# A change to a kernel

A Trainium2 kernel in raw Bass. Each change is traced through the code before it is run; then its result is given, and at the end why.

## The inputs

From the reference program:

~~~python
D_MODEL = 1024
BATCH = 1
SEQ = 512
DEPTH = 1
PLE_DIM = 256
HEAD_DIM = 64
MOBA_HEADS = 8
MOBA_BLOCK = 256
MOBA_TOPK = 3
MOBA_Q_CHUNK = 32
NSA_HEADS = 8
NSA_KV_GROUPS = 2
NSA_HPG = NSA_HEADS // NSA_KV_GROUPS
NSA_CMP_LEN = 32
NSA_CMP_STRIDE = 16
NSA_CMP_HIDDEN = 2 * HEAD_DIM
NSA_SEL_BLOCK = 64
NSA_SEL_TOPN = 16
NSA_WINDOW = 512
NSA_Q_CHUNK = 64
WIN_Q_BLOCK = 128
REL_BUCKETS = 32
REL_MAX_DIST = 128
N_ATTN_HEADS = MOBA_HEADS + NSA_HEADS
MOBA_WIDTH = MOBA_HEADS * HEAD_DIM
NSA_WIDTH = NSA_HEADS * HEAD_DIM
NSA_KV_WIDTH = NSA_KV_GROUPS * HEAD_DIM
NSA_GATE_COLS = 3 * NSA_HEADS
MERGE_COLS = 2 * D_MODEL
IN_SIZES = (MOBA_WIDTH, MOBA_WIDTH, MOBA_WIDTH, NSA_WIDTH) + (NSA_KV_WIDTH,) * 6 + (NSA_GATE_COLS, MERGE_COLS)
IN_COLS = 3 * MOBA_WIDTH + NSA_WIDTH + 6 * NSA_KV_WIDTH + NSA_GATE_COLS + MERGE_COLS
D_FF = 128 * (-(-8 * D_MODEL // (3 * 128)))
CONV_W = 3
RMS_EPS = 1e-6
SCALE = HEAD_DIM ** -0.5
kernel_name = 'hybrid_moba_nsa_convffn_ple'
~~~

The reference program's inputs, by name, type and shape:

~~~text
x: float32 [1, 512, 1024]
p: float32 [1, 1, 512, 256]
rel_bias: float32 [16, 32]
attn_norm: float32 [1, 1024]
w_in: float32 [1, 1024, 4888]
moba_q_gain: float32 [1, 64]
moba_k_gain: float32 [1, 64]
nsa_q_gain: float32 [1, 64]
nsa_k_gain: float32 [1, 3, 64]
cmp_pos_k: float32 [1, 32, 64]
cmp_w1_k: float32 [1, 2048, 128]
cmp_w2_k: float32 [1, 128, 64]
cmp_pos_v: float32 [1, 32, 64]
cmp_w1_v: float32 [1, 2048, 128]
cmp_w2_v: float32 [1, 128, 64]
w_br_moba: float32 [1, 512, 1024]
w_br_nsa: float32 [1, 512, 1024]
w_o: float32 [1, 1024, 1024]
ffn_norm: float32 [1, 1024]
w_up: float32 [1, 1024, 5632]
conv_w: float32 [1, 3, 5632]
conv_b: float32 [1, 5632]
w_down: float32 [1, 2816, 1024]
w_ple_gate: float32 [1, 1024, 1024]
w_ple: float32 [1, 256, 1024]
~~~

## The kernel

This version passes the check below. Parts that the changes do not touch are left out, as marked.

~~~python
import itertools
from contextlib import ExitStack
import numpy as np
import concourse.bass as bass
from concourse import mybir
ALU = mybir.AluOpType
ACT = mybir.ActivationFunctionType
F32 = mybir.dt.float32
F32R = mybir.dt.float32r
I32 = mybir.dt.int32
AX = mybir.AxisListType.X
P = 128
S, D, DH = 512, 1024, 64
# ... lines 14 to 52 left out
def layer(nc, A, out):
# ... lines 54 to 121 left out
        w, row, stop = PROJ[t]
# ... lines 123 to 153 left out
    TAIL = [(k, slice(0, S)) for k in range(7)] + [(7, slice(0, 256)), (7, slice(256, 512))]
# ... lines 155 to 165 left out
    w1_d = [A["cmp_w1_k"].rearrange("l (c p) h -> p (l c) h", p=P), A["cmp_w1_v"].rearrange("l (c p) h -> p (l c) h", p=P)]
# ... lines 167 to 170 left out
    with ExitStack() as ctx:
        def sem(n):
            return ctx.enter_context(nc.semaphore(n))
        R = ctx.enter_context(nc.sbuf_tensor("split_arena", [P, 16384], F32R))
        F = ctx.enter_context(nc.sbuf_tensor("plain_arena", [P, 14272], F32))
# ... lines 176 to 179 left out
        PS = ctx.enter_context(nc.psum_tensor("banks", [P, 8, 512], F32))
        def r3(o, a, b, arena=R):
            return arena[:, o:o + a * b].rearrange("p (a b) -> p a b", a=a)
        def f3(o, a, b):
            return F[:, o:o + a * b].rearrange("p (a b) -> p a b", a=a)
# ... lines 185 to 189 left out
        V = AF[:, 8192:10240].rearrange("p (s t c) -> p s t c", s=4, t=NT)
        VC = AF[:, 10240:10496].rearrange("p (g c) -> p g c", g=2)
        QQ = [r3(o, 2, S, AR) for o in (0, 1024, 2048)]
        Kh = AR[:, 3072:5120].rearrange("p (s e q) -> p s e q", s=2, e=2)
        Kl = AR[:, 5120:7168].rearrange("p (s e q) -> p s e q", s=2, e=2)
        KC = r3(7168, 2, 64, AR)
        KCh, KCl = KC[:, :, 0:32], KC[:, :, 32:64]
        yTh, yTl = r3(0, KT, S), r3(4096, KT, S)
        h2h, h2l = r3(0, KT, S), r3(4096, KT, S)
        W2h, W2l = r3(8192, RING, 512), r3(12288, RING, 512)
        mTh, mTl = r3(0, KT, S, L), r3(4096, KT, S, L)
        pTh, pTl = r3(20480, 2, S, L), r3(21504, 2, S, L)
        gTh, gTl = r3(0, NF, S, L), r3(NF * S, NF, S, L)
        raw = f3(0, KT, CW)
        graw = f3(3072, KT, P)
        strip = F[:, 4096:6144].rearrange("p (s e c) -> p s e c", s=2, e=2)
        prob = f3(6144, 4, S)
        xnat = f3(4096, NT, D)
        tcmp = f3(6144, 4, S)
        qkv = f3(8192, NT, CW)
        sq = F[:, 9728:10752].rearrange("p (t c) -> p t c", t=NT)
        qn = F[:, 9728:11776].rearrange("p (t v c) -> p t v c", t=NT, v=4)
# ... lines 212 to 218 stand in the diff
        rows = f3(9216, 3, P)
        ytmp = f3(8192, 7, S)
        raw2 = f3(0, RING, 512)
        x1T = f3(4096, KT, S)
        xs = F[:, 8192:9216]
        gb = f3(9216, 2, S)
        ga = f3(10240, 4, S)
        spare = F[:, 12288:12800]
        sumsq = F[:, 12288:12800]
        xg = F[:, 9216:10240]
        sqt = f3(8192, 4, S)
        rdiag = F[:, 9216:9728]
        rbc = F[:, 9728:10240]
        hst = f3(10240, 2, S)
        ppst = [F[:, o:o + S] for o in (11264, 11776, 8192, 8704)]
        ya, yl = f3(8192, 2, S), f3(10240, 2, S)
        x2n = f3(8192, NT, D)
        thb = f3(4096, 4, S)
        ppb = f3(6144, 4, S)
        ident = F[:, 12800:12928]
        cst = F[:, 12928:13168]
        gsig = F[:, 13168:13264].rearrange("p (t c) -> p t c", t=NT)
# ... lines 241 to 244 left out
        hid = F[:, 13728:13852]
        sqt2 = f3(13728, 2, 256)
        kcn = F[:, 13852:13852 + 256].rearrange("p (g c) -> p g c", g=2)
        w2c = F[:, 14108:14236].rearrange("p (v c) -> p v c", v=2)
        neg8 = st[:, 100:102]
        mneg, rsum = st[:, 0:4], st[:, 4:8]
        rsum_c, mneg_c = st[:, 104:112], st[:, 112:120]
        ssx = st[:, 16:20]
        ss = st[:, 20:36]
        s_k = st[:, 36:38]
        CONVB, POSK, POSV, GQ, CONVW = 16, 60, 76, 92, 98
        x_in = [sem(f"x_in{i}") for i in range(NT)]
        const_in, rbt_in, w2c_in = sem("const_in"), sem("rbt_in"), sem("w2c_in")
        raw0_in = [sem("raw0_in0"), sem("raw0_in1")]
        raw_in = [sem(f"raw_in{k}") for k in range(KT)]
        graw_in = sem("graw_in")
        strip_in = [sem("strip_in0"), sem("strip_in1")]
        skew_out = sem("skew_out")
        w1k_in = sem("w1k_in")
        y_out, g_out = sem("y_out"), sem("g_out")
        y_in = sem("y_in")
        pool_const = sem("pool_const")
        rtab_done = sem("rtab_done")
        x_sq = sem("x_sq")
        h_nat = sem("h_nat")
# ... lines 270 to 275 stand in the diff
        w_hi, w_lo = sem("w_hi"), [sem("w_lo_even"), sem("w_lo_odd")]
        g_hi, g_lo = sem("g_hi"), [sem("g_lo_first"), sem("g_lo_second")]
        w_used, gate_filled = sem("w_used"), sem("gate_filled")
        dup_pool, dup_act = sem("dup_pool"), sem("dup_act")
        qkv_done = sem("qkv_done")
        sq_done, ss_done = sem("sq_done"), sem("ss_done")
        guess_done, root_done = sem("guess_done"), sem("root_done")
        norm_done = sem("norm_done")
        vec_hi, vec_lo = sem("vec_hi"), sem("vec_lo")
        v_done = sem("v_done")
        gate_tanh = sem("gate_tanh")
        gsig_tanh = sem("gsig_tanh")
        tcmp_a, tcmp_b = sem("tcmp_a"), sem("tcmp_b")
        bp_done = sem("bp_done")
        strip_c_clear, strip_c_done, ones_again = sem("strip_c_clear"), sem("strip_c_done"), sem("ones_again")
        vc_done = sem("vc_done")
        hid_done = sem("hid_done")
        kcn_done = sem("kcn_done")
        kc_hi, kc_lo = sem("kc_hi"), sem("kc_lo")
        score, biased, exped = sem("score"), sem("biased"), sem("exped")
        rinv, scaled, scaled_cmp = sem("rinv"), sem("scaled"), sem("scaled_cmp")
        turned, pt_done = sem("turned"), sem("pt_done")
        pv_done = sem("pv_done")
# ... lines 299 to 357 left out
            if n < 4:
                return n % 2, e
            return (n - 4) // 2, (0 if br == "slc" else 1)
        def vslot(n):
            return n if n < 4 else (n - 4) // 2
        def qslot(n):
            return 2 if n == NPAIR - 1 else n % 2
        def vec_groups(w):
            n = w - 1
            if w == 6:
                return [(0, 2, "q", qslot(5), GQ + 2), (2, 4, "q", qslot(7), GQ + 2)]
            if n < 4:
                return [(0, 2, "q", qslot(n), GQ), (2, 4, "k", n % 2, GQ + 1)]
            return [(0, 2, "q", qslot(n), GQ + 2), (2, 3, "k", (n - 4) // 2, GQ + 4), (3, 4, "k", (n - 4) // 2, GQ + 5)]
        def x_again(tt):
            if tt < 2:
                return x1T[:, :, (2 + tt) * P:(3 + tt) * P]
            return (xs if tt == 2 else xg).rearrange("p (k c) -> p k c", k=KT)
        p_nat = x1T[:, :, 3 * P:4 * P]
        def tail_bank(k, cs):
            return k if cs.start == 0 else 0
        def x_bank(tt):
# ... lines 380 to 386 stand in the diff
            return {"cmp": 0, "slc": 1, "win": 2}[br]
        block = ctx.enter_context(nc.Block())
        @block.sync
        def _(sp):
            for tt in range(NT):
                sp.dma_start(xnat[:, tt, :], x_d[tt]).then_inc(x_in[tt], 16)
            def load_unit(w, kts):
                for kt in kts:
                    if w > 0:
                        wait_weights(sp, w - 1, kt)
                    if w <= 4:
                        n = w - 1
                        src = win[kt][:, 0:1536].rearrange("p (a c) -> p a c", a=3)[:, :, n * P:(n + 1) * P]
                        sp.dma_start(raw[:, kt, :].rearrange("p (a c) -> p a c", a=3), src).then_inc(raw_in[kt], 16)
                    else:
                        n = w - 5
                        if w == 6:
                            src = win[kt][:, C_NQ:C_NQ + 512].rearrange("p (a b c) -> p a b c", a=2, b=2)[:, :, 1, :]
                            sp.dma_start(raw[:, kt, 0:2 * P].rearrange("p (a c) -> p a c", a=2), src).then_inc(raw_in[kt], 16)
                        else:
                            sp.dma_start(raw[:, kt, 0:P], win[kt][:, C_NQ + n * P:C_NQ + (n + 1) * P]).then_inc(raw_in[kt], 16)
                            g = n // 2
# ... lines 409 to 419 left out
            def load_gate_weights(j):
                if j > 0:
                    sp.wait_ge(g_lo[0], j)
                    sp.wait_ge(g_lo[1], j)
                sp.dma_start(graw[:, :, :], A["w_in"].rearrange("l (k p) n -> p (l k) n", p=P)[
                    :, :, C_MG + j * P:C_MG + (j + 1) * P]).then_inc(graw_in, 16)
# ... lines 426 to 436 left out
                      (rows[POSV:POSV + 16, 0, :], A["cmp_pos_v"].rearrange("l (r a) c -> (l r) (a c)", a=2)),
                      (rows[:, 1, :], cw[0:P, :]), (rows[0:4, 2, :], cw[P:P + 4, :])]
            for dst, src in blocks:
                sp.dma_start(dst, src).then_inc(const_in, 16)
            def load_chunk(c):
                kind, a, kt = CHUNKS[c]
                if c >= RING:
                    sp.wait_ge(w2_lo, c - RING + 1)
                dst = raw2[:, c % RING, :]
                n0, n1 = a * 512, (a + 1) * 512
                src = {"bra": lambda: brm[kt][:, n0:n1], "brb": lambda: brn[kt][:, n0:n1], "wo": lambda: wo_d[kt][:, n0:n1],
                       "ple": lambda: pl_d[kt][:, n0:n1], "dn": lambda: dn_d[kt][:, n0:n1], "pg": lambda: pg_d[kt][:, n0:n1],
                       "up": lambda: up_d[kt][:, :, a * 256:(a + 1) * 256]}[kind]()
                if kind == "up":
                    dst = dst.rearrange("p (h c) -> p h c", h=2)
                sp.dma_start(dst, src).then_inc(raw2_in[c % RING], 16)
            wk = A["w_in"].rearrange("l (k p) n -> p (l k) n", p=P)
            for half in range(2):
                ks = slice(4 * half, 4 * half + 4)
                sp.dma_start(raw[:, ks, 0:256], wk[:, ks, C_KC:C_KC + 256]).then_inc(raw0_in[half], 16)
                sp.dma_start(raw[:, ks, 256:280], wk[:, ks, C_NG:C_NG + 24]).then_inc(raw0_in[half], 16)
            load_gate_weights(0)
# ... lines 459 to 466 stand in the diff
                width = part.shape[1]
# ... lines 468 to 477 stand in the diff
            load_unit(3, range(KT))
            load_gate_weights(3)
            for t in range(T):
                n, k = STEPS[t]["n"], STEPS[t]["k"]
                if k == 0 and n + 1 < NPAIR:
                    load_strips(n + 1)
                if n == NPAIR - 1 and k == 1:
                    wait_weights(sp, W_UNITS - 1, KT - 2)
                    wait_weights(sp, W_UNITS - 1, KT - 1)
                    for c in range(6):
                        load_chunk(c)
                if k == 4 and n > 0:
                    spill_y(n - 1)
                if n == NPAIR - 1 and k == 5:
                    sp.wait_ge(y_out, 16 * 7)
                    for m in range(7):
                        sp.dma_start(ytmp[:, m, :], y_d[m]).then_inc(y_in, 16)
                if t in SPLIT and SPLIT[t][0] + 1 < W_UNITS:
                    load_unit(SPLIT[t][0] + 1, SPLIT[t][1])
                for j, end in gate_end.items():
                    if t == end + 1:
                        spill_gate(j)
                if t in GSPLIT and GSPLIT[t] + 1 < NGATE:
                    load_gate_weights(GSPLIT[t] + 1)
# ... lines 502 to 517 left out
            sp.wait_ge(turned, T)
# ... lines 519 to 555 left out
            for i, (k, cs) in enumerate(TAIL):
                sp.wait_ge(o_done, i + 1)
                ng, tt = k // 4, k % 4
                part = slice(ng * 512 + cs.start, ng * 512 + cs.stop)
# ... lines 560 to 564 left out
        def _(pool):
            pool.memset(ident, 0.0).then_inc(pool_const, 1)
# ... lines 567 to 569 left out
            pool.affine_select(out=ident, in_=ident, compare_op=ALU.not_equal, fill=1.0, base=0,
# ... lines 571 to 606 left out
            def root(w, half, rounds):
                number = 2 * (w - 2) + half
                c = slice(8 * half, 8 * half + 8)
# ... lines 610 to 621 left out
                        pool.wait_ge(root_done, done + 4)
            pool.wait_ge(h_nat, 2 * NT)
            for kt in range(KT):
                pool.wait_ge(w_hi, kt + 1)
                pool.tensor_tensor(Wl[:, kt, 0:ucols(0)], raw[:, kt, 0:ucols(0)], Wh[:, kt, 0:ucols(0)].bitcast(F32), ALU.subtract).then_inc(w0_lo, 1)
            split_gate(0)
            pool.wait_ge(rbt_in, 16)
            pool.wait_ge(pool_const, 8)
            for b, (lo, hi) in enumerate(bucket_edges()):
                ins = pool.tensor_scalar(rtab[:, S - hi:S - lo], rbt[:, b:b + 1].broadcast_to([16, hi - lo]), -1.0, None, ALU.mult)
            ins.then_inc(rtab_done, 1)
            pool.wait_ge(cst_done, 1)
            for tt in range(2):
                pool.wait_ge(qkv_done, tt + 1)
                for a in range(2):
                    ins = pool.tensor_copy(qn[:, tt, :, a * DH:(a + 1) * DH], qkv[:, tt, 0:256].rearrange("p (v c) -> p v c", v=4))
            ins.then_inc(dup_pool, 1)
            split_unit(1, range(KT))
            split_gate(1)
            for kv in range(2):
                for g in range(2):
                    pool.wait_ge(tcmp_b, 2 * kv + g + 1)
# ... lines 644 to 650 stand in the diff
                        ins = pool.tensor_tensor(o[:, g, 8 * half:8 * half + 8, :], tk,
                                                 pos.unsqueeze(2).broadcast_to([P, 8, NCMP]), ALU.add)
                ins.then_inc(bp_done, 1)
            split_unit(2, range(KT))
            take_values(1)
            split_gate(2)
            def y_low(m):
                pool.wait_ge(yt_hi, m + 1)
                pool.tensor_tensor(yTl[:, m, :], ytmp[:, m, :], yTh[:, m, :].bitcast(F32), ALU.subtract).then_inc(yt_lo[0], 1)
            for t in range(T + 1):
                if t >= T - 1:
                    y_low(2 * (t - T + 1))
                if t >= 1:
                    scale(t - 1)
                if t == T:
                    break
                if t in SPLIT:
                    split_unit(*SPLIT[t])
                if t in VALUES and VALUES[t] != 6:
                    take_values(VALUES[t])
                if t in ROOT:
                    root(*ROOT[t])
# ... lines 673 to 698 left out
        def _(act):
# ... lines 700 to 707 left out
            def take_proj(w, tt):
                act.wait_ge(proj_filled, 4 * w + tt + 1)
                if w == 1:
                    act.wait_ge(dup_pool, 1)
                    act.wait_ge(dup_act, 1)
                    act.wait_ge(gsig_tanh, 1)
                if w > 1:
                    act.wait_ge(norm_done, 2 if w == 2 else norm_number(w - 1, tt))
                    if w < 7 and tt == 0:
                        act.wait_ge(v_done, w - 1)
                nc.scalar.activation(qkv[:, tt, 0:ucols(w)], PS[:, proj_bank(w, tt), 0:ucols(w)], ACT.Copy).then_inc(qkv_done, 1)
            def w_high(w, kts):
                for kt in kts:
                    wait_unit(act, w, kt)
                    nc.scalar.activation(Wh[:, kt, 0:ucols(w)], raw[:, kt, 0:ucols(w)], ACT.Copy).then_inc(w_hi, 1)
# ... lines 723 to 730 left out
            def squares(w):
                k = nvec(w)
                act.wait_ge(qkv_done, 4 * w + 4)
                act.wait_ge(cmp_hidden, 1)
                nc.scalar.activation(sq[:, :, 0:k * DH], qkv[:, :, 0:k * DH], ACT.Square).then_inc(sq_done, 1)
            def vec_high(x):
# ... lines 737 to 739 left out
                nc.scalar.activation(dst, PS[:, vec_bank(1, x), :], ACT.Copy, scale=cst[:, g:g + 1]).then_inc(vec_hi, 1)
            def tile_high(w, tt):
                n, q = w - 1, slice(P * tt, P * (tt + 1))
# ... lines 743 to 745 left out
                for v0, v1, kind, sl, g in vec_groups(w):
                    dst = QQ[sl][:, :, q] if kind == "q" else Kh[:, sl, v0 - 2:v1 - 2, q]
                    ins = nc.scalar.activation(dst, PS[:, 1, P * v0:P * v1].rearrange("p (v c) -> p v c", v=v1 - v0), ACT.Copy, scale=cst[:, g:g + 1])
# ... lines 749 to 759 left out
            def gather_strip(n):
# ... lines 761 to 765 left out
                for q in range(NT):
                    c0 = P * (NT - 1 - q) + CMP_LEN - 1
                    m = 7 + 8 * q
                    ins = nc.scalar.activation(strip_c[:, q, :, 0:m], strip[:, n % 2, :, c0:c0 + 16 * (m - 1) + 1:16], ACT.Copy)
                ins.then_inc(strip_c_done, 1)
            def take_probs(t):
                s = STEPS[t]
                u, i = s["u"], s["i"]
                act.wait_ge(turned, t + 1)
                if u >= 4:
                    act.wait_ge(pv_done, values_of[u - 4])
                if s["br"] == "cmp":
                    nc.scalar.activation(PT[:, u % 4, 0, :], PS[:, 4 + t % 2, :], ACT.Copy).then_inc(pt_done, 1)
                else:
                    nc.scalar.activation(PT[:, u % 4, 0:i + 1, P * i:P * (i + 1)],
                                         PS[:, 4 + t % 2, 0:P * (i + 1)].rearrange("p (j q) -> p j q", j=i + 1), ACT.Copy).then_inc(pt_done, 1)
            def take_gate(j):
                act.wait_ge(gate_filled, j + 1)
                if j > 0:
                    act.wait_ge(g_out, 16 * j)
                nc.scalar.activation(gstage, PS[:, 7, :], ACT.Tanh, scale=0.5).then_inc(gate_tanh, 1)
            def gate_high(j):
                act.wait_ge(graw_in, 16 * (j + 1))
                act.wait_ge(gate_filled, j - 1)
                nc.scalar.activation(Gh[j % 2], graw, ACT.Copy).then_inc(g_hi, 1)
            def split_chunk(c):
# ... lines 792 to 796 left out
                    act.wait_ge(vec_filled, vec_number(W_UNITS - 1, 3))
                nc.scalar.activation(W2h[:, c % RING, :], raw2[:, c % RING, :], ACT.Copy).then_inc(w2_hi, 1)
            w_high(0, range(KT))
            act.wait_ge(cst_turned, 3)
            nc.scalar.activation(cst[:, 0:CONVW + P + 4], PS[:, 0, 0:CONVW + P + 4], ACT.Copy).then_inc(cst_done, 1)
            act.wait_ge(cst_done, 1)
            for kt in range(KT):
                act.wait_ge(x_turned, kt + 1)
                nc.scalar.activation(hTh[:, kt, :], PS[:, turn_bank(kt), :], ACT.Copy, scale=cst[:, kt:kt + 1]).then_inc(hT_hi, 1)
            for tt in range(NT):
                if tt >= 2:
                    act.wait_ge(proj_filled, tt + 1)
                    for a in range(2):
                        ins = nc.scalar.activation(qn[:, tt, :, a * DH:(a + 1) * DH],
                                                   PS[:, proj_bank(0, tt), 0:256].rearrange("p (v c) -> p v c", v=4), ACT.Copy)
                    if tt == 3:
                        ins.then_inc(dup_act, 1)
                take_proj(0, tt)
            act.wait_ge(qkv_done, 4)
            nc.scalar.activation(gsig, qkv[:, :, 256:280], ACT.Tanh, scale=0.5).then_inc(gsig_tanh, 1)
            for x in range(4):
                act.wait_ge(vec_filled, x + 1)
                nc.scalar.activation(tcmp[0:DH, x, :], PS[0:DH, vec_bank(0, x), :], ACT.Copy).then_inc(tcmp_a, 1)
# ... lines 820 to 832 stand in the diff
                vec_high(2 * tt + 1)
            act.wait_ge(cmp_out, 1)
            vps = PS[0:NCMP, cmp_bank["out"], P:2 * P].rearrange("p (g c) -> p g c", g=2)
            act.wait_ge(pool_const, 8)
            act.wait_ge(kcn_done, 1)
            for e in range(2):
                ins = nc.scalar.activation(VC[32 * e:32 * e + NCMP, :, e * DH:(e + 1) * DH], vps, ACT.Copy)
            ins.then_inc(vc_done, 1)
            act.wait_ge(cmp_turned, 1)
            for g in range(2):
                ins = nc.scalar.activation(KCh[:, g, 0:NCMP], PS[:, cmp_bank["turned"], 32 * g:32 * g + NCMP], ACT.Copy, scale=cst[:, GQ + 3:GQ + 4])
            ins.then_inc(kc_hi, 1)
            take_proj(2, 2)
            for tt in range(3):
                squares_tile(2, tt)
            for t in range(T + LAG):
                n, k, w = (STEPS[t]["n"], STEPS[t]["k"], STEPS[t]["n"] + 2) if t < T else (NPAIR, 0, 0)
                for j, end in gate_end.items():
                    if t == end + 1:
                        take_gate(j)
                for done in proj_end(t):
                    take_proj(*done)
                    squares_tile(*done)
# ... lines 856 to 872 left out
                if T - 2 <= t < T + 2:
                    for m in range(2 * (t - T + 2), min(2 * (t - T + 2) + 2, 7)):
                        nc.scalar.activation(yTh[:, m, :], ytmp[:, m, :], ACT.Copy).then_inc(yt_hi, 1)
                    split_chunk(4 + t - T + 2)
            act.wait_ge(pv_done, values_count[T - 1])
            nc.scalar.activation(yTh[:, 7, :], PS[:, 6, :], ACT.Copy).then_inc(yt_hi, 1)
            def take_x(tt):
                for half in range(2):
                    b = x_bank(tt) + half
                    act.wait_ge(xs_tr, tt + 1)
                    nc.scalar.activation(x1T[:, 4 * half:4 * half + 4, P * tt:P * (tt + 1)],
                                         PS[:, b, :].rearrange("p (k q) -> p k q", k=4), ACT.Copy).then_inc(xT_done, 1)
# ... lines 885 to 899 left out
            def gelu(f):
                act.wait_ge(ya_conv, f + 1)
                nc.scalar.activation(ya[:, f % 2, :], ya[:, f % 2, :], ACT.Gelu_apprx_tanh).then_inc(gelu_done, 1)
            def g_high(f):
# ... lines 904 to 906 left out
                nc.scalar.activation(gTh[:, f, :], ya[:, f % 2, :], ACT.Copy).then_inc(gT_hi, 1)
            def take_pp(k):
# ... lines 909 to 913 left out
                nc.scalar.activation(ppst[k % 4], PS[:, k % 4, :], ACT.Copy, scale=0.5).then_inc(pp_ev, 1)
            for c in range(RING, NC + 10):
# ... lines 916 to 920 left out
                if kind == "brb" and kt == 3:
                    for m in range(4):
                        i = 4 * a + m
                        act.wait_ge(br_sum, i + 1)
                        nc.scalar.activation(mTh[:, i, :], ga[:, m, :], ACT.Copy, scale=0.5).then_inc(mT_hi, 1)
                if kind == "wo" and a == 0 and kt in (3, 6):
                    take_x({3: 2, 6: 3}[kt])
                if kind == "wo" and a == 0 and kt == 4:
                    for k in range(2):
                        act.wait_ge(p_tr, k + 1)
                        nc.scalar.activation(pTh[:, k, :], PS[:, 6 + k, :], ACT.Copy).then_inc(pT_hi, 1)
# ... lines 932 to 941 left out
                if kind == "ple" and (a, kt) == (1, 0):
                    act.wait_ge(bc_mm, 1)
                    nc.scalar.activation(rbc, PS[:, 4, :], ACT.Copy).then_inc(bc_done, 1)
                    for i in range(KT):
                        act.wait_ge(h2_f, i + 1)
                        nc.scalar.activation(h2h[:, i, :], hst[:, i % 2, :], ACT.Copy).then_inc(h2_hi, 1)
# ... lines 948 to 961 left out
                if kind == "dn" and kt == NF - 1:
                    for m in range(4):
                        i = 4 * a + m
                        act.wait_ge(x2_done, i + 1)
                        nc.scalar.activation(h2h[:, i, :], x1T[:, i, :], ACT.Copy).then_inc(x2_hi, 1)
# ... lines 967 to 981 left out
        def _(dve):
# ... lines 983 to 1036 left out
            dve.wait_ge(pool_const, 4)
            for kt in range(KT):
                dve.wait_ge(hT_hi, kt + 1)
                nc.vector.scalar_tensor_tensor(out=hTl[:, kt, :], in0=PS[:, turn_bank(kt), :], scalar=cst[:, kt:kt + 1],
                                               in1=hTh[:, kt, :].bitcast(F32), op0=ALU.mult, op1=ALU.subtract).then_inc(hT_lo, 1)
            for c in (GQ, GQ + 2):
                link(nc.vector.tensor_scalar(cst[:, c:c + 1], cst[:, c:c + 1], -(DH ** -0.5), None, ALU.mult))
            gate_high(0)
            gate_low(0)
            split_unit(1, range(KT))
            for x in range(4):
                dve.wait_ge(tcmp_a, x + 1)
                nc.vector.tensor_copy(tcmp[DH:P, x, 0:S - 1], PS[DH:P, vec_bank(0, x), 1:S]).then_inc(tcmp_b, 1)
            dve.wait_ge(gsig_tanh, 1)
            link(nc.vector.tensor_scalar(gsig, gsig, 0.5, 0.5, ALU.mult, ALU.add))
            nc.vector.memset(gsig[0:CMP_LEN - 1, 0, 0:HN], 0.0)
            gate_high(1)
            gate_low(1)
            def sums(w, tt):
                k, q = nvec(w), (w - 2) * NT + tt
                dve.wait_ge(sq_done, q + 2)
                nc.vector.reduce_sum(ss[:, k * tt:k * (tt + 1)], sqt2[:, q % 2, 0:k * DH].rearrange("p (v c) -> p v c", v=k), AX).then_inc(ss_done, 1)
            def norm_first():
# ... lines 1060 to 1066 stand in the diff
                    v = slice(half, 4, 2)
                    for a in range(2):
                        ins = nc.vector.tensor_tensor(qn[:, :, v, a * DH:(a + 1) * DH], i[:, :, v, :],
                                                      r[:, :, v].unsqueeze(3).broadcast_to([P, NT, 2, DH]), ALU.mult)
                    ins.then_inc(norm_done, 1)
            def guess(w, half):
                c = slice(8 * half, 8 * half + 8)
                dve.wait_ge(ss_done, NT * (w - 2) + 2 * half + 2)
                if w > 2:
                    dve.wait_ge(norm_done, norm_number(w - 1, 2 * half + 1))
                first_guess(rq[:, c], st[:, 40:56][:, c], st[:, 60:76][:, c], ss[:, c], 1.0 / DH, guess_done)
            def normalise(w, tt):
                dve.wait_ge(root_done, 12 * (2 * (w - 2) + tt // 2 + 1))
                y = rq[:, 4 * tt:4 * tt + 4]
                dve.wait_ge(vec_filled, vec_number(w - 1, 3 if w == 2 else tt))
                o = qn[:, tt].rearrange("p v (a c) -> p v a c", a=2)
                i = qkv[:, tt, 0:2 * P].rearrange("p (v c) -> p v c", v=4).unsqueeze(2).broadcast_to([P, 4, 2, DH])
                r = y.unsqueeze(2).unsqueeze(3).broadcast_to([P, 4, 2, DH])
                nc.vector.tensor_tensor(o, i, r, ALU.mult).then_inc(norm_done, 1)
            def vec_low(x):
                dve.wait_ge(vec_hi, x + 1)
                c = column(1, x)
                if c < 2:
# ... lines 1090 to 1094 left out
            def tile_low(w, tt):
                q = slice(P * tt, P * (tt + 1))
# ... lines 1097 to 1104 left out
            def bias(t):
# ... lines 1106 to 1108 left out
                if t >= 4:
                    dve.wait_ge(turned, t - 3)
# ... lines 1111 to 1145 left out
            kps = PS[0:NCMP, cmp_bank["out"], 0:P]
            vps = PS[0:NCMP, cmp_bank["out"], P:2 * P].rearrange("p (g c) -> p g c", g=2)
# ... lines 1148 to 1164 left out
            for g in range(2):
                ins = nc.vector.scalar_tensor_tensor(out=KCl[:, g, 0:NCMP], in0=PS[:, cmp_bank["turned"], 32 * g:32 * g + NCMP], scalar=cst[:, GQ + 3:GQ + 4],
# ... lines 1167 to 1172 left out
            for t in range(T + LAG):
# ... lines 1174 to 1176 left out
                if 1 <= t <= T:
                    invert(t - 1)
                if t < T and STEPS[t]["br"] == "cmp":
                    bias(t)
                for done in proj_end(t):
                    sums(*done)
                if t - 1 in TURN:
                    tile_low(*TURN[t - 1])
                if t in SPLIT:
                    w_low(*SPLIT[t])
                if t in TILE:
                    normalise(*TILE[t])
                if t in GUESS:
                    guess(*GUESS[t])
                if t in GSPLIT:
                    gate_low(GSPLIT[t])
                if T - 1 <= t < T + 2:
                    m = 2 * (t - T + 1) + 1
                    dve.wait_ge(yt_hi, m + 1)
                    nc.vector.tensor_tensor(yTl[:, m, :], ytmp[:, m, :], yTh[:, m, :].bitcast(F32), ALU.subtract).then_inc(yt_lo[1], 1)
                if t < T and n > 0 and k == VLAG - 1:
                    dve.wait_ge(pv_done, values_count[last_t[n - 1]])
# ... lines 1199 to 1205 stand in the diff
            for mg in range(2):
                for m in range(4):
                    dve.wait_ge(chunk_done, cidx[("bra", mg, 3)] + 1)
                    dve.wait_ge(ga_in[m], 16 * (mg + 1))
                    nc.vector.scalar_tensor_tensor(out=ga[:, m, :], in0=ga[:, m, :], scalar=1.0, in1=PS[:, m, :],
                                                   op0=ALU.add, op1=ALU.mult).then_inc(brA_done, 1)
                for m in range(4):
                    i = 4 * mg + m
                    dve.wait_ge(chunk_done, cidx[("brb", mg, 3)] + 1)
                    dve.wait_ge(gb_in[i % 2], 16 * (i // 2 + 1))
                    dve.wait_ge(brA_done, i + 1)
                    nc.vector.scalar_tensor_tensor(out=gb[:, i % 2, :], in0=gb[:, i % 2, :], scalar=1.0, in1=PS[:, 4 + m, :],
                                                   op0=ALU.add, op1=ALU.mult).then_inc(brB_done, 1)
                    dve.wait_ge(brB_done, i + 1)
                    nc.vector.tensor_tensor(ga[:, m, :], ga[:, m, :], gb[:, i % 2, :], ALU.add).then_inc(br_sum, 1)
                for m in range(4):
                    i = 4 * mg + m
                    dve.wait_ge(mT_hi, i + 1)
                    nc.vector.scalar_tensor_tensor(out=mTl[:, i, :], in0=ga[:, m, :], scalar=0.5, in1=mTh[:, i, :].bitcast(F32),
                                                   op0=ALU.mult, op1=ALU.subtract).then_inc(mT_lo, 1)
            for k in range(2):
                dve.wait_ge(pT_hi, k + 1)
# ... lines 1228 to 1242 left out
            for tt in range(NT):
                ins = nc.vector.tensor_scalar(rdiag[:, tt * P:(tt + 1) * P], ident, st[:, 80 + tt:81 + tt], None, ALU.mult)
# ... lines 1245 to 1298 left out
        def _(pe):
# ... lines 1300 to 1303 left out
            def turn_consts():
                pe.wait_ge(const_in, 16 * 11)
                pe.wait_ge(pool_const, 4)
                for k, (o0, nr) in enumerate(((0, CONVW), (CONVW, P), (CONVW + P, 4))):
                    nc.tensor.transpose(PS[:, 0, o0:o0 + nr], rows[0:nr, k, :], ident[0:nr, 0:nr]).then_inc(cst_turned, 1)
            def turn_input(kt):
# ... lines 1310 to 1313 left out
                for tt in range(NT):
                    pe.wait_ge(h_nat, NT * (kt // 4) + tt + 1)
                    ins = nc.tensor.transpose(PS[:, turn_bank(kt), P * tt:P * (tt + 1)], xnat[:, tt, P * kt:P * (kt + 1)], ident)
                ins.then_inc(x_turned, 1)
            def project(w, tt, kts=range(KT)):
# ... lines 1319 to 1325 left out
                for kt in kts:
                    wait_weights(pe, w, kt)
                    pe.wait_ge(hT_lo, kt + 1)
                    t_ = slice(P * tt, P * (tt + 1))
# ... lines 1330 to 1334 left out
            def turn_vector(w, x):
# ... lines 1336 to 1345 left out
                    pe.wait_ge(norm_done, column(w, x) % 2 + 1)
                for tt in range(NT):
                    ins = nc.tensor.transpose(PS[:, vec_bank(w, x), P * tt:P * (tt + 1)], qn[:, tt, column(w, x), :], ident)
                ins.then_inc(vec_filled, 1)
            def turn_tile(w, tt):
                pe.wait_ge(vec_lo, vec_number(w, tt) - 5)
                pe.wait_ge(norm_done, norm_number(w, tt))
                for v in range(4):
                    ins = nc.tensor.transpose(PS[:, 1, P * v:P * (v + 1)], qn[:, tt, v, :], ident)
                ins.then_inc(vec_filled, 1)
            def gate(j, kts=range(KT)):
                if kts[0] == 0:
                    pe.wait_ge(g_lo[0], j + 1)
                    if j:
                        pe.wait_ge(gate_tanh, j)
                    if j == 2:
                        pe.wait_ge(vc_done, 1)
                    if j in (3, 4, 5):
                        pe.wait_ge(qkv_done, 4 * j + 4)
                for kt in kts:
                    if kt == 4:
                        pe.wait_ge(g_lo[1], j + 1)
# ... lines 1368 to 1383 stand in the diff
                pe.wait_ge(gate_tanh, 2)
                for kv in range(2):
                    for g in range(2):
                        o = (2 * kv + g) * DH
                        ins = nc.tensor.matmul(PS[0:NCMP, cmp_bank["out"], o:o + DH], hid[:, 62 * kv + 31 * g:62 * kv + 31 * (g + 1)], w2c[:, kv, :],
                                               start=True, stop=True)
                ins.then_inc(cmp_out, 1)
            def turn_compressed_keys():
                pe.wait_ge(kcn_done, 1)
                for g in range(2):
                    ins = nc.tensor.transpose(PS[:, cmp_bank["turned"], 32 * g:32 * g + NCMP], kcn[0:NCMP, g, :], ident[0:NCMP, 0:NCMP])
                ins.then_inc(cmp_turned, 1)
# ... lines 1396 to 1403 stand in the diff
                    pe.wait_ge(vec_lo, vectors_needed(n, s["k"]))
                o = PS[:, 2 + t % 2, :]
                if s["br"] == "cmp":
                    pe.wait_ge(kc_lo, 1)
                    g = (n - 4) // 2
                    for q in range(NT):
                        for e in range(2):
                            oq = o[:, P * q + 64 * e:P * q + 64 * e + 64]
                            ins = nc.tensor.matmul(oq, QQ[qslot(n)][:, e, P * q:P * (q + 1)], KC[:, g, :], start=True, stop=True)
                else:
                    ks, ke = kslot(n, e, s["br"])
                    nk = P * (i + 1)
                    nc.tensor.matmul(o[:, 0:nk], QQ[qslot(n)][:, e, P * i:P * (i + 1)], Kh[:, ks, ke, 0:nk], start=True, stop=False)
                    ins = nc.tensor.matmul(o[:, 0:nk], QQ[qslot(n)][:, e, P * i:P * (i + 1)], Kl[:, ks, ke, 0:nk], start=False, stop=True)
                ins.then_inc(score, 1)
            def turn_probs(t):
                s = STEPS[t]
                if s["br"] == "cmp":
                    pe.wait_ge(scaled_cmp, cmp_steps(t))
                else:
                    pe.wait_ge(scaled, t + 1 - cmp_steps(t))
                if t == 0:
# ... lines 1426 to 1430 left out
                if s["br"] == "cmp":
                    for q in range(NT):
                        ins = nc.tensor.transpose(PS[:, 4 + t % 2, P * q:P * (q + 1)], prob[:, t % 4, P * q:P * (q + 1)], ident)
                else:
                    for j in range(s["i"] + 1):
                        ins = nc.tensor.transpose(PS[:, 4 + t % 2, P * j:P * (j + 1)], prob[:, t % 4, P * j:P * (j + 1)], ident)
                ins.then_inc(turned, 1)
# ... lines 1438 to 1462 left out
            def project_first():
                pe.wait_ge(cst_done, 1)
                for pair in ((0, 1), (2, 3)):
                    for kt in range(KT):
                        wait_weights(pe, 0, kt)
                        pe.wait_ge(hT_lo, kt + 1)
                        for tt in pair:
                            t_ = slice(P * tt, P * (tt + 1))
                            ins = three(PS[:, proj_bank(0, tt), 0:ucols(0)], hTh[:, kt, t_], hTl[:, kt, t_], Wh[:, kt, 0:ucols(0)], Wl[:, kt, 0:ucols(0)],
                                        kt == 0, kt == KT - 1)
                            if kt == KT - 1:
                                ins.then_inc(proj_filled, 1)
                        if pair[1] == NT - 1 and kt < KT - 1:
                            ins.then_inc(w_used, 1)
            warm(20)
            turn_consts()
            warm(16)
            for kt in range(KT):
                turn_input(kt)
            project_first()
            gate(0)
            for x in range(4):
# ... lines 1485 to 1494 stand in the diff
            turn_vector(1, 1)
            project(2, 1)
            turn_vector(1, 2)
            turn_vector(1, 3)
            turn_compressed_keys()
            project(2, 2)
            for t in range(T):
                if STEPS[t]["k"]:
                    scores(t)
                if t >= LAG:
                    turn_probs(t - LAG)
                if t >= VLAG and STEPS[t - VLAG]["due"]:
                    values(t - VLAG)
                opens = t in PROJ and PROJ[t][1] % KT == 0
                if t in GATE and opens:
                    gate(*GATE[t])
                if t in PROJ:
                    for part in segments(t):
                        project(*part)
                if not STEPS[t]["k"]:
                    scores(t)
                if t in GATE and not opens:
# ... lines 1517 to 1519 left out
            def turn_x(tt):
# ... lines 1521 to 1525 left out
                for kt in range(KT):
                    ins = nc.tensor.transpose(PS[:, b + kt // 4, P * (kt % 4):P * (kt % 4 + 1)], x_again(tt)[:, kt, :], ident)
                ins.then_inc(xs_tr, 1)
            def turn_p():
                pe.wait_ge(p_in, 16 * NT)
                pe.wait_ge(brB_done, 8)
                for k in range(2):
                    for tt in range(NT):
                        ins = nc.tensor.transpose(PS[:, 6 + k, P * tt:P * (tt + 1)], p_nat[:, 2 * tt + k, :], ident)
# ... lines 1535 to 1548 left out
            def turn_x2(half):
                pe.wait_ge(x2_done, 4 * half + 4)
                for tt in range(NT):
                    for kt in range(4):
                        ins = nc.tensor.transpose(PS[:, 4 * half + tt, P * kt:P * (kt + 1)], x1T[:, 4 * half + kt, P * tt:P * (tt + 1)], ident)
                    ins.then_inc(x2_tr, 1)
            for c in range(NC):
# ... lines 1556 to 1643 left out
                for m in (0, 1, 3, 2) if kind == "brb" else range(4):
                    cs = slice(P * m, P * (m + 1))
# ... lines 1646 to 1658 left out
            def last_gate(kt, k, cs):
                w_, t_ = cidx[("pg", 1, kt)] % RING, slice(P * (k - 4), P * (k - 3))
# ... lines 1661 to 1688 left out
~~~

## The check

Each version is built for the chip and then run in the instruction-level simulator with its race detector on. The run must end, and the outputs must be finite and agree with the reference within bounds. A version can fail by a data race, a semaphore race, a deadlock, NaN or inf, wrong values, a read of memory that it has not written, or a refusal by the build. The simulator fills memory that was never written with NaN and refuses most reads of bytes that still belong to an earlier tile.

## Change 1, to the kernel above

~~~diff
--- before.py
+++ after.py
@@ -212,7 +212,8 @@
         bp = f3(9728, 2, 1024)
         ystage = F[:, 11776:12288]
         gstage = F[:, 12288:12800]
-        w1k = f3(4096, 16, P)
+        w1 = [f3(4096, 16, P), AF[:, 0:2048].rearrange("p (a b) -> p a b", a=16)]
+        hid_rows = AF[:, 2048:2176]
         rtab = F[0:16, 11776:12288]
         masked = F[0:16, 13536:13664]
         rbt = F[0:16, 8900:8932]
@@ -270,6 +271,7 @@
         proj_filled, vec_filled = sem("proj_filled"), sem("vec_filled")
         cst_turned, x_turned = sem("cst_turned"), sem("x_turned")
         cmp_hidden, cmp_out, cmp_turned = sem("cmp_hidden"), sem("cmp_out"), sem("cmp_turned")
+        hid_act, hid_turned = sem("hid_act"), sem("hid_turned")
         hT_hi, hT_lo = sem("hT_hi"), sem("hT_lo")
         cst_done = sem("cst_done")
         w0_lo = sem("w0_lo")
@@ -380,7 +382,7 @@
             return (4, 6, 4, 4)[tt]
         def up_bank(u):
             return 4 * ((u + 1) % 2)
-        cmp_bank = {"hidden": 2, "out": 7, "turned": 5}
+        cmp_bank = {"hidden": 2, "hidden_turned": (3, 4), "out": 7, "turned": 5}
         def cmp_steps(t):
             return sum(s["br"] == "cmp" for s in STEPS[:t + 1])
         def cat(br):
@@ -459,8 +461,9 @@
             for v, nm in enumerate(("cmp_w2_k", "cmp_w2_v")):
                 sp.dma_start(w2c[:, v, :], A[nm].rearrange("l k n -> (l k) n")).then_inc(w2c_in, 16)
             sp.wait_ge(x_turned, KT)
-            sp.dma_start(w1k, w1_d[0]).then_inc(w1k_in, 16)
+            sp.dma_start(w1[0], w1_d[0]).then_inc(w1k_in, 16)
             load_unit(1, range(KT))
+            sp.dma_start(w1[1], w1_d[1]).then_inc(w1k_in, 16)
             load_gate_weights(1)
             sp.wait_ge(rtab_done, 1)
             for c0, part in ((0, rtab), (S, masked)):
@@ -468,10 +471,8 @@
                 sp.dma_start(skew_d[:, :, c0:c0 + width], part.unsqueeze(1).broadcast_to([16, NREP, width])).then_inc(skew_out, 16)
             spill_gate(0)
             load_unit(2, range(KT))
+            load_gate_weights(2)
             sp.wait_ge(cmp_hidden, 1)
-            sp.dma_start(w1k, w1_d[1]).then_inc(w1k_in, 16)
-            load_gate_weights(2)
-            sp.wait_ge(cmp_hidden, 2)
             sp.wait_ge(skew_out, 32)
             load_strips(0)
             spill_gate(1)
@@ -644,7 +645,7 @@
                 pool.wait_ge(tcmp_a, 2 * kv + 2)
                 pool.wait_ge(vec_filled, 4)
                 for half in range(2):
-                    o = bp[:, kv, 0:992].rearrange("p (g l n) -> p g l n", g=2, l=16)
+                    o = bp[:, kv, 0:992].rearrange("p (l g n) -> p g l n", g=2, l=16)
                     pos = cst[:, (POSV if kv else POSK) + 8 * half:(POSV if kv else POSK) + 8 * half + 8]
                     for g in range(2):
                         tk = tcmp[:, 2 * kv + g, 16 * half:16 * half + 496].rearrange("p (n l) -> p l n", l=16)[:, 0:16:2, :]
@@ -820,13 +821,16 @@
             take_gate(0)
             for tt in range(3):
                 take_proj(1, tt)
+            act.wait_ge(cmp_hidden, 1)
             for kv in range(2):
-                act.wait_ge(cmp_hidden, kv + 1)
-                nc.scalar.activation(hid[:, kv * 62:kv * 62 + 62], PS[:, cmp_bank["hidden"] + kv, 0:62], ACT.Gelu_apprx_tanh).then_inc(hid_done, 1)
-                if kv == 0:
-                    take_proj(1, 3)
-                    squares(1)
-                    take_gate(1)
+                r = slice(64 * kv, 64 * kv + 62)
+                nc.scalar.activation(hid_rows[r, :], PS[r, cmp_bank["hidden"], 0:P], ACT.Gelu_apprx_tanh).then_inc(hid_act, 1)
+            take_proj(1, 3)
+            squares(1)
+            act.wait_ge(hid_turned, 1)
+            for kv in range(2):
+                nc.scalar.activation(hid[:, 62 * kv:62 * kv + 62], PS[:, cmp_bank["hidden_turned"][kv], 0:62], ACT.Copy).then_inc(hid_done, 1)
+            take_gate(1)
             for tt in range(2):
                 take_proj(2, tt)
                 vec_high(2 * tt)
@@ -1060,7 +1064,7 @@
                 dve.wait_ge(sq_done, 1)
                 link(nc.vector.reduce_sum(ss.rearrange("p (t v) -> p t v", t=NT), sq.rearrange("p t (v c) -> p t v c", v=4), AX))
                 rsqrt(rq[:, 0:16], ss, 1.0 / DH, 16)
-                dve.wait_ge(cmp_hidden, 2)
+                dve.wait_ge(cmp_hidden, 1)
                 r = rq[:, 0:16].rearrange("p (t v) -> p t v", t=NT)
                 i = qkv[:, :, 0:2 * P].rearrange("p t (v c) -> p t v c", v=4)
                 for half in range(2):
@@ -1199,7 +1203,7 @@
                     if n > 1:
                         dve.wait_ge(y_out, 16 * (n - 1))
                     else:
-                        dve.wait_ge(cmp_hidden, 2)
+                        dve.wait_ge(cmp_hidden, 1)
                     nc.vector.tensor_copy(ystage, PS[:, 6, :]).then_inc(y_evac, 1)
             dve.wait_ge(yt_hi, 8)
             nc.vector.tensor_tensor(yTl[:, 7, :], PS[:, 6, :], yTh[:, 7, :].bitcast(F32), ALU.subtract).then_inc(y_evac, 1)
@@ -1368,16 +1372,22 @@
                     ins = three(PS[:, 7, :], Gh[j % 2][:, kt, :], Gl[j % 2][:, kt, :], hTh[:, kt, :], hTl[:, kt, :], kt == 0, kt == KT - 1)
                 if kts[-1] == KT - 1:
                     ins.then_inc(gate_filled, 1)
-            def compress(kv):
-                pe.wait_ge(w1k_in, 16 * (kv + 1))
-                pe.wait_ge(bp_done, kv + 1)
+            def compress():
+                pe.wait_ge(w1k_in, 32)
+                pe.wait_ge(bp_done, 2)
                 pe.wait_ge(hT_lo, KT)
-                o = bp[:, kv, 0:992].rearrange("p (g l n) -> p g l n", g=2, l=16)
                 for c in range(16):
-                    wt = w1k[:, c, :]
-                    ins = nc.tensor.matmul(PS[:, cmp_bank["hidden"] + kv, 0:62].rearrange("p (g n) -> p g n", g=2), wt, o[:, :, c, :],
-                                           start=(c == 0), stop=(c == 15))
+                    for kv in range(2):
+                        o = bp[:, kv, 0:992].rearrange("p (l m) -> p l m", l=16)
+                        ins = nc.tensor.matmul(PS[64 * kv:64 * kv + 62, cmp_bank["hidden"], 0:P], o[:, c, :], w1[kv][:, c, :],
+                                               start=(c == 0), stop=(c == 15))
                 ins.then_inc(cmp_hidden, 1)
+            def turn_hidden():
+                pe.wait_ge(hid_act, 2)
+                for kv in range(2):
+                    r = slice(64 * kv, 64 * kv + 62)
+                    ins = nc.tensor.transpose(PS[:, cmp_bank["hidden_turned"][kv], 0:62], hid_rows[r, :], ident[r, r])
+                ins.then_inc(hid_turned, 1)
             def compress_out():
                 pe.wait_ge(hid_done, 2)
                 pe.wait_ge(w2c_in, 32)
@@ -1396,8 +1406,10 @@
             def scores(t):
                 s = STEPS[t]
                 n, e, i = s["n"], s["e"], s["i"]
-                if t < 2:
-                    pe.wait_ge(hid_done, t + 1)
+                if t == 0:
+                    pe.wait_ge(hid_act, 2)
+                if t == 1:
+                    pe.wait_ge(hid_done, 1)
                 if t >= 2:
                     pe.wait_ge(biased, t - 1)
                 if vectors_needed(n, s["k"]):
@@ -1485,10 +1497,10 @@
                 turn_vector(0, x)
             for tt in range(NT):
                 if tt == 3:
-                    compress(0)
+                    compress()
                 project(1, tt)
+            turn_hidden()
             gate(1)
-            compress(1)
             project(2, 0)
             compress_out()
             turn_vector(1, 0)
~~~

### Trace

1. Hunks in order.
 - `w1k` becomes `w1`: `w1[0]` is F 4096:6144 as before, `w1[1]` is AF 0:2048. `hid_rows` is new at AF 2048:2176.
 - Two semaphores are added, `hid_act` and `hid_turned`.
 - `cmp_bank` gains `"hidden_turned": (3, 4)`.
 - SP loads `w1[1]` after `load_unit(1)`. `load_gate_weights(2)` moves before the `cmp_hidden` wait, and `cmp_hidden` 2 becomes 1.
 - The Pool layout of `bp` changes from (g l n) to (l g n).
 - ACT runs gelu into `hid_rows`, then `take_proj(1, 3)`, `squares(1)`, two copies into `hid`, and `take_gate(1)`.
 - Two DVE waits on `cmp_hidden` drop from 2 to 1.
 - PE gets one merged `compress()` with swapped operands and a `turn_hidden()`.
 - `scores` waits on `hid_act` 2 at t=0 and `hid_done` 1 at t=1.
 - The PE prologue calls `compress()` before `project(1, 3)` and `turn_hidden()` after it.

2. Layout of `bp`. Pool writes `o[:, g, 8 * half:8 * half + 8, :]` of the view `"p (l g n) -> p g l n"`. Element (g,l,n) lands at 62l+31g+n. PE reads `"p (l m) -> p l m"` with l=16, so m=31g+n and 16·62=992. For c=0, 7 and 15 the slices are 0:62, 434:496 and 930:992. Every byte is written, by the two halves and two groups of one kv. The index agrees.

3. Values of `compress`. The stationary operand is `o[:, c, :]`, [128,62]; the moving one is `w1[kv][:, c, :]`, [128,128]. The output is [62,128], the transpose of the old [128,62] product. `turn_hidden` transposes it back after the elementwise gelu. `hid[:, 62 * kv:62 * kv + 62]` then has column 62kv+31g+n, which `compress_out` reads as `62 * kv + 31 * g`. The matrices agree. `bp` is an F view and `w1[1]` an AF view; AF also carries `V` and `VC`, while F32R names come from AR, so the printed naming makes both operands plain fp32.

4. Do the two interleaved groups in bank 2 clear each other? kv=0 writes partitions 0:62, quadrants 0 and 1; kv=1 writes 64:126, quadrants 2 and 3. The Trainium skill's PSUM page says a first matmul clears bits over the bank times the quadrants written, and that groups in different quadrants are independent. At c=0 each clears only its own half. Columns 0:128 of fp32 fit a bank. Output starting at partition 64 is a legal column tile with M=62. This closes.

5. `turn_hidden` operands. `hid_rows[64:126, :]` and `ident[64:126, 64:126]` both start at partition 64, and the slice of the identity is an identity. The two transposes sit on different row tiles (0 and 64), and the skill says two row tiles may not write one PSUM bank at once. The outputs go to banks 3 and 4, so they do not meet. Rows 62, 63, 126 and 127 of `hid_rows` are never written and never read.

6. Arena overlap. `QQ[0]` and `QQ[1]` lie on AR 0:2048, and `QQ[2]` on 2048:3072. `vec_high` writes views of AR, so it does not touch `w1[1]`, which is on AF. ACT passes `act.wait_ge(cmp_hidden, 1)` first, and the only increment is on the last matmul, kv=1 at c=15. The first printed `vec_high` follows. `hid_rows`, on AF, does not meet `QQ[2]`, on AR. Earlier users of AF 0:2176 would stand in lines left out; the printed names give none.

7. F reuse. `sq` covers `bp[0]`, and `qn` covers both halves of `bp`. `squares` waits `cmp_hidden` 1, and `norm_first` waits 1, which now means both products finished. `strip` overlays `w1[0]`; SP waits `cmp_hidden` 1 before `load_strips(0)`. Does any unseen line still wait for 2? The printed waits are all changed; lines left out are not guessed at.

8. DMA count. `pe.wait_ge(w1k_in, 32)` needs both loads in full, 16 each, so the sharing of one semaphore is harmless. The 16 threshold is no longer waited on.

9. Deadlock. PE stands at `compress()` needing `bp_done` 2 and `w1k_in` 32.
 - Pool reaches the second bp through `split_unit(1)`, `split_gate(1)` and `tcmp_b` 4, the last from DVE copies after `vec_filled` 4. Nothing printed between kv=0 and kv=1 needs the first product.
 - SP reaches `w1[1]` after `load_unit(1)`, which needs unit 0 used by `project_first`.
 - ACT does `take_gate(0)`, `take_proj(1, 0..2)`, then waits `cmp_hidden`. PE goes on to `project(1, 3)`, then waits `hid_act` 2, which ACT gives before `take_proj(1, 3)`.
 - ACT waits `hid_turned`, given before `gate(1)`. `gate(1)` needs `g_lo` 2 and `gate_tanh` 1. `take_gate(1)` needs `g_out` 16 from `spill_gate(0)`, which SP reaches before the `cmp_hidden` wait.
 - `compress_out` needs `hid_done` 2 and `gate_tanh` 2, and both come without PE passing it.
 The chain ends.

10. `load_gate_weights(2)` earlier: it waits `g_lo` at 2 on both halves, so `graw` is free. The F range 3072:4096 does not touch `w1[0]` at 4096.

11. Banks in time. Bank 2: `scores(0)` waits `hid_act` 2, after both gelus. Bank 3: `scores(1)` waits `hid_done` 1. Bank 4: `compress_out` has PE wait `hid_done` 2, so every later PE write to bank 4 follows ACT's read. Only `gate(1)` on bank 7 and `project(2, 0)` come between.

12. Could bank 4 hold something still unread when `turn_hidden` writes it? The `vec_bank(0, x)` vectors were read, since `bp_done` 2 implies `tcmp_a` 4 and `tcmp_b` 4. `take_proj(1, 0..2)` precede `hid_act` on ACT, whose queue is strict FIFO, and `hid_act` fires on a later completion. `take_proj(1, 3)` follows `hid_act`, so `proj_bank(1, 3)` must not be 3 or 4. The old `compress(1)` wrote bank 3 right there with no wait on that read, so 3 is excluded. For 4 the deciding lines of `proj_bank` are left out, as they are for `project(2, 0)`.

13. `hid_rows` gelu reads PSUM at partitions 64:126 and writes SBUF at the same ones; ACT may do both. The copies to `hid` precede `squares_tile(2, ...)` on `sqt2`, which still follows `cmp_out`.

14. Weighing. No certain fault appears. The riskiest new access is `turn_hidden` writing bank 4; `bp_done` 2, `hid_act` 2 and the later `hid_done` 2 close its printed neighbours, with `proj_bank` the one unseen term. The forecast is a pass.

Verdict before the run: it passes the check (chance of passing: 75 in 100).

### Result

The version passed the check. It also gave the right result on a Trainium2 chip.

## Why change 1 passed

A near version failed with a data race:

~~~text
PsumBankConflict: PSUM bank conflict (core 0): PE WRITE(banks) and the earlier PE WRITE(banks) both use PSUM bank 3, partitions 0-31, and nothing orders them: the earlier instruction is PE instruction #336 and engine PE is only synchronized with PE instructions through #311. PSUM collision: two Tensor Engine matmuls from different row tiles (stationary operands at SBUF partitions 0 and 64, tiling mode 64x128) write the same PSUM bank quadrant (partitions 0-127 and 0-127) without ordering. The PE array runs different row tiles of one tiling mode concurrently; on trn2 this is NRT error 1004 (PSUM_COLLISION) at 4 or more fp32 columns per matmul and silently wrong sums at 1-2 columns.
[cut]
~~~

From that version to this one:

~~~diff
--- before.py
+++ after.py
@@ -383,5 +383,5 @@
         def up_bank(u):
             return 4 * ((u + 1) % 2)
-        cmp_bank = {"hidden": 2, "out": 7, "turned": 5}
+        cmp_bank = {"hidden": 2, "hidden_turned": (3, 4), "out": 7, "turned": 5}
         def cmp_steps(t):
             return sum(s["br"] == "cmp" for s in STEPS[:t + 1])
@@ -829,5 +829,6 @@
             squares(1)
             act.wait_ge(hid_turned, 1)
-            nc.scalar.activation(hid, PS[:, cmp_bank["hidden"] + 1, 0:124], ACT.Copy).then_inc(hid_done, 1)
+            for kv in range(2):
+                nc.scalar.activation(hid[:, 62 * kv:62 * kv + 62], PS[:, cmp_bank["hidden_turned"][kv], 0:62], ACT.Copy).then_inc(hid_done, 1)
             take_gate(1)
             for tt in range(2):
@@ -1386,8 +1387,8 @@
                 for kv in range(2):
                     r = slice(64 * kv, 64 * kv + 62)
-                    ins = nc.tensor.transpose(PS[:, cmp_bank["hidden"] + 1, 62 * kv:62 * kv + 62], hid_rows[r, :], ident[r, r])
+                    ins = nc.tensor.transpose(PS[:, cmp_bank["hidden_turned"][kv], 0:62], hid_rows[r, :], ident[r, r])
                 ins.then_inc(hid_turned, 1)
             def compress_out():
-                pe.wait_ge(hid_done, 1)
+                pe.wait_ge(hid_done, 2)
                 pe.wait_ge(w2c_in, 32)
                 pe.wait_ge(gate_tanh, 2)
~~~

The place most easily broken is `turn_hidden`. Its two transposes take stationary data from `hid_rows[0:62]` and `hid_rows[64:126]`, so they run on row tiles 0 and 64, and both write all 128 partitions of PSUM. What keeps them right is `"hidden_turned": (3, 4)` with the output `PS[:, cmp_bank["hidden_turned"][kv], 0:62]`: each row tile gets its own bank.

The near version wrote both to `PS[:, cmp_bank["hidden"] + 1, 62 * kv:62 * kv + 62]`, that is bank 3, columns 0:62 and 62:124. Disjoint columns did not help. The message names two PE writes to bank 3 with operands at SBUF partitions 0 and 64 and nothing ordering them, which fits this pair.

The deciding rule is in the message and in the Trainium skill's PSUM page: different row tiles may not write one bank at the same time, and software must order them. The two accumulation groups of `compress()`, 16 matmuls each, share bank 2 safely, because their outputs differ in partitions: 0:62 and 64:126 are different quadrants, and both operands span all 128 rows.

The second bank brings its own waits: two copies increment `hid_done`, and `compress_out` waits for 2.

The trace in hindsight. The forecast was right. Step 5 decided it: it names row tiles 0 and 64, the rule, and banks 3 and 4. Step 4 rightly closes the shared bank 2 by quadrants.

Step 11 holds for PE writes after `compress_out`. Its next sentence rightly sets apart `gate(1)` and `project(2, 0)`, which come after `turn_hidden` and before that wait.

Step 9 is false in one reason: it says that `load_unit(1)` needs unit 0 used by `project_first`. SP calls `wait_weights(sp, w - 1, kt)`, and `project_first` itself calls `wait_weights(pe, 0, kt)` ahead of its matmuls, so that helper cannot be waiting for those matmuls. The conclusion that SP reaches `w1[1]` stands.

Steps 6, 7 and 12 rested on left-out lines: earlier users of AF 0:2176, unseen waits for 2, and `proj_bank`. The simulator pass settles these doubts for the checker; the chip run shows a right result only.

To carry over. When a change adds transposes or matmuls of one tiling mode whose stationary operands start at different row tiles, check that their outputs lie in different PSUM banks or quadrants or are ordered; disjoint columns of one bank are not enough.
